# A change to a kernel

A Trainium2 kernel in Tile for eight cores. Each change is traced through the code before it is run; then its result is given, and at the end why.

## The reference

~~~python
import jax, jax.numpy as jnp
from jax import lax
import numpy as np
D_MODEL = 2048
BATCH = 1
SEQ = 1024
DEPTH = 1
D_MIX = D_MODEL
RWKV_W = D_MIX // 2
HGRN_W = D_MIX - RWKV_W
RWKV_HEAD = 64
RWKV_HEADS = RWKV_W // RWKV_HEAD
HGRN_EXPAND = 128
HGRN_HEADS = HGRN_W // HGRN_EXPAND
HGRN_DV = HGRN_W // HGRN_HEADS
DECAY_LORA = 96
A_LORA = 96
CHUNK = 64
NORM_EPS = 1e-6
LNX_EPS = 64e-5
N_RWKV_COLS = 4 * RWKV_W + DECAY_LORA + A_LORA
N_HGRN_COLS = 4 * HGRN_W
N_IN = N_RWKV_COLS + N_HGRN_COLS
kernel_name = "hymba_rwkv7_hgrn2_layer"
def rmsnorm(x, g, eps=NORM_EPS):
    xf = x.astype(jnp.float32)
    y = xf * lax.rsqrt(jnp.mean(xf * xf, axis=-1, keepdims=True) + eps)
    return (y * g.astype(jnp.float32)).astype(x.dtype)
def token_shift(p):
    return jnp.pad(p[:, :-1], ((0, 0), (1, 0), (0, 0)))
def rwkv7_mix(pr, mu, w0, w2, a0, a2, k_k, k_a, r_k, lnx_w, lnx_b):
    B, T, _ = pr.shape
    H, N = RWKV_HEADS, RWKV_HEAD
    pm = pr + mu * (token_shift(pr) - pr)
    idx = np.cumsum([RWKV_W, RWKV_W, RWKV_W, RWKV_W, DECAY_LORA])
    r, k, v, gate, wd, ad = jnp.split(pm, idx, axis=-1)
    w_log = -jax.nn.softplus(-(w0 + jnp.tanh(wd) @ w2)) - 0.5
    decay = jnp.exp(-jnp.exp(w_log))
    a = jax.nn.sigmoid(a0 + ad @ a2)
    kk = (k * k_k).reshape(B, T, H, N)
    kk = kk / jnp.maximum(jnp.linalg.norm(kk, axis=-1, keepdims=True), 1e-12)
    k = k * (1.0 + (a - 1.0) * k_a)
    hs = lambda z: z.reshape(B, T, H, N)
    r4, k4, v4, d4, a4 = hs(r), hs(k), hs(v), hs(decay), hs(a)
    avec = -kk
    bvec = kk * a4
    def step(S, inp):
        rt, wt, kt, vt, at, bt = inp
        Sa = jnp.einsum('bhvk,bhk->bhv', S, at)
        S = S * wt[:, :, None, :] + Sa[..., None] * bt[:, :, None, :] + vt[..., None] * kt[:, :, None, :]
        y = jnp.einsum('bhvk,bhk->bhv', S, rt)
        return S, y
    tm = lambda z: jnp.transpose(z, (1, 0, 2, 3))
    S0 = jnp.zeros((B, H, N, N), jnp.float32)
    _, y = lax.scan(step, S0, (tm(r4), tm(d4), tm(k4), tm(v4), tm(avec), tm(bvec)))
    y = jnp.transpose(y, (1, 0, 2, 3))
    mean = jnp.mean(y, axis=-1, keepdims=True)
    var = jnp.mean(jnp.square(y - mean), axis=-1, keepdims=True)
    y = (y - mean) * lax.rsqrt(var + LNX_EPS)
    y = y.reshape(B, T, RWKV_W) * lnx_w + lnx_b
    bonus = jnp.sum(r4 * k4 * r_k, axis=-1, keepdims=True) * v4
    y = y + bonus.reshape(B, T, RWKV_W)
    return y * jax.nn.silu(gate)
def hgrn2_mix(ph, lb, norm_g):
    B, T, _ = ph.shape
    H, DK, DV, C = HGRN_HEADS, HGRN_EXPAND, HGRN_DV, CHUNK
    nC = T // C
    q, f_raw, i, gate = jnp.split(ph, 4, axis=-1)
    f = lb + (1.0 - lb) * jax.nn.sigmoid(f_raw)
    k = 1.0 - f
    logf = jnp.log(f)
    def chunked(z, d):
        return jnp.transpose(z.reshape(B, nC, C, H, d), (1, 0, 3, 2, 4))
    qc, kc, vc = chunked(q, DK), chunked(k, DK), chunked(i, DV)
    Gc = jnp.cumsum(chunked(logf, DK), axis=-2)
    causal = (jnp.arange(C)[:, None] >= jnp.arange(C)[None, :])[None, None, :, :, None]
    def step(S, inp):
        qt, kt, vt, Gt = inp
        G_last = Gt[:, :, -1, :]
        inter = jnp.einsum('bhtk,bhkv->bhtv', qt * jnp.exp(Gt), S)
        Dlt = Gt[:, :, :, None, :] - Gt[:, :, None, :, :]
        E = jnp.where(causal, jnp.exp(jnp.where(causal, Dlt, 0.0)), 0.0)
        A = jnp.einsum('bhtk,bhsk,bhtsk->bhts', qt, kt, E)
        intra = jnp.einsum('bhts,bhsv->bhtv', A, vt)
        kdec = kt * jnp.exp(G_last[:, :, None, :] - Gt)
        S = S * jnp.exp(G_last)[..., None] + jnp.einsum('bhsk,bhsv->bhkv', kdec, vt)
        return S, inter + intra
    S0 = jnp.zeros((B, H, DK, DV), jnp.float32)
    _, o = lax.scan(step, S0, (qc, kc, vc, Gc))
    o = jnp.transpose(o, (1, 0, 3, 2, 4)).reshape(B, T, H, DV)
    o = o * lax.rsqrt(jnp.mean(o * o, axis=-1, keepdims=True) + NORM_EPS)
    o = o.reshape(B, T, HGRN_W) * norm_g
    return o * jax.nn.silu(gate)
def setup_float32(seed: int = 0) -> dict:
    key = jax.random.key(0)
    ks = jax.random.split(key, 20)
    f32 = jnp.float32
    nrm = lambda k, s, sc: (jax.random.normal(k, s, f32) * sc)
    return {
        "x": nrm(ks[0], (BATCH, SEQ, D_MODEL), 1.0),
        "norm_g": 1.0 + nrm(ks[1], (DEPTH, D_MODEL), 0.02),
        "w_in": nrm(ks[2], (DEPTH, D_MODEL, N_IN), D_MODEL ** -0.5),
        "mu": jax.random.uniform(ks[3], (DEPTH, N_RWKV_COLS), f32, 0.0, 1.0),
        "w0": jax.random.uniform(ks[4], (DEPTH, RWKV_W), f32, -4.0, 0.0),
        "w2": nrm(ks[5], (DEPTH, DECAY_LORA, RWKV_W), 0.1),
        "a0": nrm(ks[6], (DEPTH, RWKV_W), 0.1),
        "a2": nrm(ks[7], (DEPTH, A_LORA, RWKV_W), 0.1),
        "k_k": 0.85 + nrm(ks[8], (DEPTH, RWKV_W), 0.02),
        "k_a": 1.0 + nrm(ks[9], (DEPTH, RWKV_W), 0.02),
        "r_k": nrm(ks[10], (DEPTH, RWKV_HEADS, RWKV_HEAD), 0.1),
        "lnx_w": 1.0 + nrm(ks[11], (DEPTH, RWKV_W), 0.02),
        "lnx_b": nrm(ks[12], (DEPTH, RWKV_W), 0.01),
        "hgrn_norm_g": 1.0 + nrm(ks[13], (DEPTH, HGRN_W), 0.02),
        "lb_param": nrm(ks[14], (DEPTH + 1, HGRN_W), 0.1),
        "w_out": nrm(ks[15], (DEPTH, D_MIX, D_MODEL), D_MIX ** -0.5),
        "final_g": 1.0 + nrm(ks[16], (D_MODEL,), 0.02),
    }
def reference_float32(x, norm_g, w_in, mu, w0, w2, a0, a2, k_k, k_a, r_k, lnx_w, lnx_b,
              hgrn_norm_g, lb_param, w_out, final_g):
    f32 = jnp.float32
    lbs = jnp.cumsum(jax.nn.softmax(lb_param.astype(f32), axis=0), axis=0)
    h = x
    for l in range(DEPTH):
        hn = rmsnorm(h, norm_g[l])
        p = (hn @ w_in[l]).astype(f32)
        pr, ph = p[..., :N_RWKV_COLS], p[..., N_RWKV_COLS:]
        y_r = rwkv7_mix(pr, mu[l].astype(f32), w0[l].astype(f32), w2[l].astype(f32),
                        a0[l].astype(f32), a2[l].astype(f32), k_k[l].astype(f32),
                        k_a[l].astype(f32), r_k[l].astype(f32), lnx_w[l].astype(f32),
                        lnx_b[l].astype(f32))
        y_h = hgrn2_mix(ph, lbs[l], hgrn_norm_g[l].astype(f32))
        y = jnp.concatenate([y_r, y_h], axis=-1).astype(h.dtype)
        h = h + y @ w_out[l]
    return rmsnorm(h, final_g)
_first_inputs = setup_float32
def setup_float32(seed=0):
    import zlib
    import numpy as np
    out = dict(_first_inputs(seed))
    spreads = {}
    factors = {'a0': 4.554,
     'k_k': 8.0,
     'k_a': 8.0,
     'lnx_w': 8.0,
     'lnx_b': 8.0,
     'hgrn_norm_g': 7.459,
     'final_g': 2.899}
    for name, (base, spread) in spreads.items():
        noise = np.random.default_rng([zlib.crc32(name.encode()), seed]).standard_normal(out[name].shape)
        drawn = base * np.exp(spread * noise) if base else spread * noise
        out[name] = __import__('jax').numpy.asarray(drawn.astype(out[name].dtype))
    for name, factor in factors.items():
        out[name] = (out[name] * factor).astype(out[name].dtype)
    return out
_narrow_inputs = setup_float32
def setup_float32(seed=0):
    out = dict(_narrow_inputs(seed))
    wider = {'k_k': 11.39,
     'k_a': 3.76,
     'lnx_w': 5.09,
     'lnx_b': 10.34,
     'hgrn_norm_g': 4.25,
     'final_g': 3.26}
    for name, times in wider.items():
        mean = out[name].mean()
        out[name] = (mean + times * (out[name] - mean)).astype(out[name].dtype)
    return out
_drawn_inputs = setup_float32
def setup_float32(seed=0):
    import zlib
    import numpy as np
    out = dict(_drawn_inputs(seed))
    spreads = {}
    factors = {}
    for name, (base, spread) in spreads.items():
        noise = np.random.default_rng([zlib.crc32(name.encode()), seed]).standard_normal(out[name].shape)
        drawn = base * np.exp(spread * noise) if base else spread * noise
        out[name] = __import__('jax').numpy.asarray(drawn.astype(out[name].dtype))
    for name, factor in factors.items():
        out[name] = (out[name] * factor).astype(out[name].dtype)
    return out
def setup_inputs():
    return {k: jnp.asarray(v).astype(jnp.bfloat16) for k, v in setup_float32(0).items()}
def reference(**inputs):
    out = reference_float32(**{k: v.astype(jnp.float32) for k, v in inputs.items()})
    return jax.tree.map(lambda v: v.astype(jnp.bfloat16), out)
~~~

## The kernel

This version passes the check below. Parts that the changes do not touch are left out, as marked.

~~~python
from contextlib import ExitStack
from concourse import mybir
import concourse.bass as bass
from concourse.libnrt import (
    PhysicalAddress,
    get_dma_mask_from_physical,
    logical_to_physical_core_id,
)
from concourse.kernels.custom_comms.mesh import (
    tile_mesh_allgather_device,
    tile_mesh_alltoall_device,
)
F32 = mybir.dt.float32
BF = mybir.dt.bfloat16
AF = mybir.ActivationFunctionType
OP = mybir.AluOpType
RG = [list(range(8))]
ALL = ("core_a", "core_b", "hbm")
RK_COLS = 4096 + 192
NORM_EPS = 1e-6
LNX_EPS = 64e-5
C_W = 0.6065306597126334
# ... lines 23 to 38 left out
def kernel(tc, ins, outs):
    nc = tc.nc
    V, A, G, T, S = nc.vector, nc.scalar, nc.gpsimd, nc.tensor, nc.sync
# ... lines 42 to 44 left out
    NS = mybir.DependencyInfo(mybir.DependencyClass.NoSync, mybir.DependencyReason.SCHED_ONLY)
    SY = mybir.DependencyInfo(mybir.DependencyClass.Sync, mybir.DependencyReason.DATA)
    with ExitStack() as es:
        cp = es.enter_context(tc.sbuf_pool(name="const", bufs=1))
        pp = es.enter_context(tc.psum_pool(name="psum", bufs=1))
        def C(shape, dt, name):
            return cp.tile(shape, dt, name=name)
        def H(shape, dt, name, bufs=1, tag=None):
            return hp.tile(shape, dt, name=name, tag=tag or name, bufs=bufs)
        def P(shape, dt, name, tag):
            return pp.tile(shape, dt, name=name, tag=tag, bufs=2)
# ... lines 56 to 59 left out
        def flat(t):
            return t[:].rearrange("p a b -> p (a b)")
# ... lines 62 to 77 left out
        def load_w(j, eng=S):
            base = j * 1024 if j < 4 else RK_COLS + (j - 4) * 1024
            return eng.dma_start(out=ws[j][:], in_=w_v[:, :, bass.ds(pid * 128 + base, 128)])
        wl_i = S.dma_start(out=wl, in_=w_lo)
        tc.add_manual_dep(wl_i.ins, xl_i.ins.name, NS, reason="the tokens first")
        ws1_i = load_w(1)
        tc.add_manual_dep(ws1_i.ins, wl_i.ins.name, NS, reason="in order")
# ... lines 85 to 94 left out
        def sel(ap, pattern, base, cm, op=OP.is_ge, fill=0.0):
            return G.affine_select(ap, ap, pattern, op, fill, base=base, channel_multiplier=cm)
        def grp(ap, g, lo, hi):
            ng = 128 // g
            n = ap.shape[1] // ng
            sel(ap, [[-g, ng], [0, n]], -lo, 1)
            return sel(ap, [[g, ng], [0, n]], hi - 1, -1)
# ... lines 102 to 129 left out
        for d_, s_ in ploads[5:]:
            ld = S.dma_start(out=d_, in_=s_)
            tc.add_manual_dep(ld.ins, ws1_i.ins.name, NS, reason="in order")
# ... lines 133 to 163 left out
        for kq in range(4):
# ... lines 165 to 175 left out
            tc.add_manual_dep(i_.ins, hn_i.ins.name, NS, reason="the first half goes first")
            hn1_i = i_
        hna_t = [cp.tile([128, 8256], BF, name=f"hna{h}") for h in range(2)]
        hna0 = hna_t[0][:, 0:8192].rearrange("p (g r k j) -> p g r k j", g=2, r=8, k=16)
        hna1 = hna_t[1][:, 0:8192].rearrange("p (r g k j) -> p r g k j", r=8, g=2, k=16)
        def gather(dst, src, stream):
            tile_mesh_allgather_device(tc, dst, src, "R P F -> S P R F", replica_groups=RG, stream=stream)
# ... lines 183 to 186 left out
        tc.add_manual_dep(pml_i.ins, pt_i.ins.name, NS, reason="the tokens first")
        i_ = V.tensor_copy(par[:, 32:34], pml[:])
        tc.add_manual_dep(i_.ins, hn_i.ins.name, NS, reason="the tokens first")
# ... lines 190 to 227 left out
        def full(name, v, dt=BF):
            t = C([128, 128], dt, name)
            i_ = G.memset(t[:], v)
            tc.add_manual_dep(i_.ins, lor_i.ins.name, SY, reason="the gathers go first")
            return t
# ... lines 233 to 241 left out
        LEVELS = (2, 4, 8, 16, 32, 64)
        m_p, p1b = {}, {}
        for m in LEVELS:
            m_p[m] = C([128, 64], BF, f"m_p{m}")
            i_ = G.memset(m_p[m][:], 1.0)
            tc.add_manual_dep(i_.ins, lor_i.ins.name, SY, reason="the gathers go first")
# ... lines 248 to 251 left out
            tc.add_manual_dep(i_.ins, lor_i.ins.name, NS, reason="the norm goes first")
# ... lines 253 to 266 left out
        for j in (0, 2, 5, 6, 4, 3, 7):
            ld = load_w(j)
            tc.add_manual_dep(ld.ins, lor_i.ins.name, SY, reason="the gathers go first")
        hn1_go = G.tensor_copy(hn[0:1, 1024:1025], hn[0:1, 1024:1025])
        tc.add_manual_dep(hn1_go.ins, ld.ins.name, SY, reason="the sections go first")
        gather(hna_t[1][:, 0:8192].rearrange("p (r f) -> p r f", r=8), hn[:, 1024:2048], 3)
        scr = C([1, 1], BF, "scr")
        hn1_in = G.tensor_copy(scr[:], hna_t[1][0:1, 0:1])
        m_h = {}
        for m in (8, 4):
            m_h[m] = C([128, 128], BF, f"m_h{m}")
            ms = G.memset(m_h[m][:], 0.0)
            if m == 8:
                tc.add_manual_dep(ms.ins, lor_i.ins.name, SY, reason="the gathers go first")
            else:
                tc.add_manual_dep(ms.ins, mask_i.ins.name, NS, reason="in order")
# ... lines 283 to 286 left out
        tc.add_manual_dep(ms.ins, mask_i.ins.name, NS, reason="in order")
        grp(m_d4[:], 4, 0, 4)
        sel(m_d4[:], [[1, 128]], 0, -1)
        def pc(i):
            return par[:, i : i + 1]
        def dc(i):
            return der[:, i : i + 1]
        def firsts(r0, r1, a0, a1, e0, e1):
            return lora[:, r0:r1, a0:a1, 1 + 33 * e0 : 2 + 33 * (e1 - 1) : 33]
        def lasts(r0, r1, e0, e1):
            return lora[:, r0:r1, :, 33 * e0 : 1 + 33 * (e1 - 1) : 33]
# ... lines 298 to 318 left out
        for a_ in phase_a:
            tc.add_manual_dep(pre6.ins, a_.ins.name, NS, reason="act table order")
        exps = []
        def act(*a, **k):
            i_ = A.activation(*a, **k)
            if a[2] in (AF.Exp, AF.Ln):
                exps.append(i_)
                tc.add_manual_dep(i_.ins, pre6.ins.name, NS, reason="act table order")
            return i_
        hp = es.enter_context(tc.sbuf_pool(name="half", bufs=1, reuse_waits="tile"))
        late = [
            (wo[:], ins["w_out"][0].rearrange("(k p) c -> p k c", p=128)),
            (xres[:], x[0].rearrange("(n t) d -> t n d", t=128)[:, :, bass.ds(pid * 256, 256)]),
            (fg[:], ins["final_g"][:].unsqueeze(0).to_broadcast([128, 256])),
        ]
        for d_, s_ in late:
            ld = S.dma_start(out=d_, in_=s_)
            tc.add_manual_dep(ld.ins, hn1_in.ins.name, SY, reason="the gathers go first")
# ... lines 337 to 343 left out
        def v4(ap):
            return ap.rearrange("p (b t) -> p b t", b=4)
        def proj(h, j):
            ps = P([128, 512], F32, "proj", "proj")
            if h == 0 and j == 1:
# ... lines 349 to 353 left out
                for i_ in pw_mm:
                    tc.add_manual_dep(i_.ins, mm_i.ins.name, NS, reason="the projection goes first")
# ... lines 356 to 360 left out
        def mixed(h, j):
# ... lines 362 to 369 left out
            if first and j != 1:
                tc.add_manual_dep(cp_i.ins, phase_a[-1].ins.name, NS, reason="lora first")
# ... lines 372 to 376 left out
        def sigm(o, z):
            e_ = H([128, 512], F32, "sg", 2)
            zc = H([128, 512], BF, "tmp", 2)
            V.tensor_scalar(zc[:], z[:], -40.0, None, OP.max)
            act(e_[:], zc[:], AF.Exp, scale=-1.0)
            act(e_[:], e_[:], AF.Ln, bias=1.0)
            act(o[:], e_[:], AF.Exp, scale=-1.0)
        def tokmajor(src, dst, tag):
            pt = P([128, 4, 128], BF, "ptk", tag)
            for b in range(4):
                T.transpose(pt[:, b, :], src[:, 128 * b : 128 * b + 128], ident[:])
            act(dst, pt[:], AF.Copy)
        def rwkv(h):
            R = {}
# ... lines 391 to 461 left out
            def hs(t, hd):
                return t[:, 4 * hd : 4 * hd + 4, :]
# ... lines 464 to 472 left out
                def hc(ap, q):
                    if len(ap.shape) == 3:
                        return ap.rearrange("p i (g q m) -> p i g q m", q=2, m=m)[:, :, :, q, :]
                    return ap.rearrange("p (g q m) -> p g q m", q=2, m=m)[:, :, q, :]
                def pgm(ap):
                    return ap.rearrange("p i (g m) -> p i g m", m=m)
# ... lines 479 to 514 left out
            for b in range(4):
                for hd in range(2):
                    sl = slice(64 * hd, 64 * hd + 64)
                    T.matmul(px[:, b, sl], lhsT=ak[:, 4 * hd + b, :], rhs=vx_t[:, b, sl], start=True, stop=True)
            act(xa[:, :, 0, :], px[:], AF.Copy)
            ua = H([128, 4, 2, 128], BF, "ua", 1, "tm")
            for bb in range(2):
                pu = P([128, 2, 2, 128], F32, "pu", "inv")
                for b2 in range(2):
                    for hd in range(2):
                        b, sl = 2 * bb + b2, slice(64 * hd, 64 * hd + 64)
                        T.matmul(pu[:, b2, :, sl], lhsT=tt[:, 4 * hd + b, :], rhs=xa[:, b, :, sl], start=True, stop=True)
                act(ua[:, 2 * bb : 2 * bb + 2], pu[:], AF.Copy)
            pm = P([128, 4, 128], F32, "pm", "inv")
# ... lines 529 to 534 left out
            for hd in range(2):
                sl = slice(64 * hd, 64 * hd + 64)
                V.tensor_tensor(mbd[sl, :, sl], pm[sl, :, sl], ident[sl, sl].unsqueeze(1).to_broadcast([64, 4, 64]), OP.add)
                V.tensor_tensor(nbd[sl, :, sl], pnn[sl, :, sl], wr[sl, 2, :].unsqueeze(2).to_broadcast([64, 4, 64]), OP.mult)
            pr = P([128, 4, 128], F32, "pr", "rg")
            for b in range(4):
                for hd in range(2):
                    sl = slice(64 * hd, 64 * hd + 64)
                    T.matmul(pr[sl, b, :], lhsT=ua[:, b, 1, sl], rhs=rb[:, 4 * hd + b, :], start=True, stop=True)
            rt = H([128, 4, 128], BF, "rt", 1, "e_c")
            V.tensor_tensor(rt[:], pr[:], v4(rh[:]), OP.add)
            py = P([128, 4, 128], F32, "py", "rg")
            for b in range(4):
                for hd in range(2):
                    sl = slice(64 * hd, 64 * hd + 64)
                    T.matmul(py[sl, b, :], lhsT=ua[:, b, 0, sl], rhs=rb[:, 4 * hd + b, :], start=b == 0, stop=False, skip_group_check=True)
                    T.matmul(py[sl, b, :], lhsT=vx_t[:, b, sl], rhs=rkm[:, 4 * hd + b, :], start=False, stop=False, skip_group_check=True)
            st = state["r"]
            if h == 1:
                st0_ = H([128, 128], BF, "st", 6)
                V.tensor_scalar(st0_[:], st[:], wr[:, 0, 0:1], None, OP.mult)
                st = st0_
            for b in range(4):
                if not (h == 1 and b == 3):
                    pst = P([128, 128], F32, "pst", "inv")
                    T.matmul(pst[:], lhsT=mbd[:, b, :], rhs=st[:], start=True, stop=True)
                    stn = H([128, 128], BF, "st", 6)
                    V.scalar_tensor_tensor(stn[:], pst[:], wr[:, 2, b : b + 1], nbd[:, b, :], OP.mult, OP.add)
                T.matmul(py[:, b, :], lhsT=st[:], rhs=rt[:, b, :], start=False, stop=b == 3, skip_group_check=True)
                st = stn
            state["r"] = st
            R["py"], R["bon"] = py, bon
            return R
        def group_norm(R):
            py, bon = R["py"], R["bon"]
            yb = H([128, 512], BF, "yb", 2, "tmp")
            act(yb[:], py[:].rearrange("p b t -> p (b t)"), AF.Copy)
            pc_ = P([128, 512], F32, "pc_", "rg")
            T.matmul(pc_[:], lhsT=cen[:], rhs=yb[:], start=True, stop=True)
            ysq = H([128, 512], BF, "tmp", 2)
            act(ysq[:], pc_[:], AF.Square)
            pv = P([128, 512], F32, "pv", "rg")
            T.matmul(pv[:], lhsT=bd64[:], rhs=ysq[:], start=True, stop=True)
            rv = H([128, 512], F32, "fr")
            act(rv[:], pv[:], AF.Ln, bias=cb[:, 1:2])
            act(rv[:], rv[:], AF.Exp, scale=-0.5)
            yn = H([128, 512], BF, "yn", 2)
            V.tensor_tensor(yn[:], pc_[:], rv[:], OP.mult)
            V.tensor_scalar(yn[:], yn[:], pc(11), pc(12), OP.mult, OP.add)
            V.tensor_tensor(yn[:], yn[:], bon[:], OP.add)
            return yn
        def gate_r(h):
            gx = mixed(h, 3)
            gs = H([128, 512], BF, "gs", 1, "e_n")
            sigm(gs, gx)
            return gx, gs
        def gate_h(h):
            pg = proj(h, 7)
            hg = H([128, 512], BF, "hgt", 1, "hq")
            act(hg[:], pg[:], AF.Copy)
            gh = H([128, 512], BF, "gh", 1, "e_p")
            sigm(gh, hg)
            return hg, gh
        def fill(am, mask, ps):
            V.copy_predicated(am[:], mask[:].bitcast(mybir.dt.uint16).unsqueeze(1).to_broadcast([128, 4, 128]), ps[:])
        def hgrn(h):
            pf = proj(h, 5)
            fe = H([128, 512], F32, "fe")
            act(fe[:], pf[:], AF.Relu, bias=cb[:, 3:4])
            act(fe[:], fe[:], AF.Exp, scale=-1.0, bias=cb[:, 3:4])
            fs_ = H([128, 512], F32, "f32b")
            act(fs_[:], fe[:], AF.Ln, bias=1.0)
            act(fs_[:], fs_[:], AF.Exp, scale=-1.0)
            hk = H([128, 512], BF, "hk")
            V.scalar_tensor_tensor(hk[:], fe[:], dc(13), fs_[:], OP.mult, OP.mult)
            act(fs_[:], fs_[:], AF.Ln, scale=dc(13), bias=dc(14))
            gg = H([128, 512], F32, "gg")
            V.tensor_tensor_scan(gg[:], scm2[:].rearrange("p b t -> p (b t)"), fs_[:], 0.0, OP.mult, OP.add)
            g4 = v4(gg[:])
            kd = H([128, 512], BF, "kd")
            for b in range(4):
                act(kd[:, 128 * b : 128 * b + 128], gg[:, 128 * b : 128 * b + 128], AF.Exp, scale=-1.0, bias=gg[:, 128 * b + 127 : 128 * b + 128])
            V.tensor_tensor(kd[:], kd[:], hk[:], OP.mult)
            kd_t = H([128, 4, 128], BF, "kd_t")
            tokmajor(kd, kd_t[:], "hg")
            egc = H([128, 4], F32, "egc")
            act(egc[:], g4[:, :, 127], AF.Exp)
            pi = proj(h, 6)
            hv = H([128, 512], BF, "hv")
            act(hv[:], pi[:], AF.Copy)
            hv_t = H([128, 4, 128], BF, "hv_t")
            tokmajor(hv, hv_t[:], "hg")
            pks = P([128, 4, 128], F32, "pks", "hg")
            for b in range(4):
                T.matmul(pks[:, b, :], lhsT=kd_t[:, b, :], rhs=hv_t[:, b, :], start=True, stop=True)
            hsb = H([128, 4, 128], BF, "hsb")
            V.tensor_copy(hsb[:, 0, :], hs_f[:])
            for b in range(4):
                if h == 0 or b < 3:
                    V.scalar_tensor_tensor(hs_f[:], hs_f[:], egc[:, b : b + 1], pks[:, b, :], OP.mult, OP.add)
                if b < 3:
                    G.tensor_copy(hsb[:, b + 1, :], hs_f[:])
            pqr = proj(h, 4)
            hq = H([128, 512], BF, "hq")
            act(hq[:], pqr[:], AF.Copy)
            q0 = H([128, 512], BF, "q0")
            act(q0[:], gg[:], AF.Exp)
            V.tensor_tensor(q0[:], q0[:], hq[:], OP.mult)
            pa1 = P([128, 4, 128], F32, "pa1", "hg")
            T.matmul(pa1[:], lhsT=zer[:], rhs=hq[:], start=True, stop=False, skip_group_check=True)
            for m in (64, 32, 16, 8, 4):
                ng = 512 // (2 * m)
                def sp(t, q):
                    return t[:].rearrange("p (g q m) -> p g q m", q=2, m=m)[:, :, q, :]
                dd = H([128, 512], F32, "dd", 3)
                gvw = gg[:].rearrange("p (g w) -> p g w", w=2 * m)
                G.tensor_tensor(
                    dd[:].rearrange("p (g w) -> p g w", w=2 * m), gvw, gvw[:, :, m - 1 : m].to_broadcast([128, ng, 2 * m]), OP.subtract
                )
                ee = H([128, 512], BF, "ee", 7)
                act(sp(ee, 0), sp(dd, 0), AF.Exp, scale=-1.0)
                act(sp(ee, 1), sp(dd, 1), AF.Exp)
                V.tensor_tensor(sp(ee, 0), sp(ee, 0), sp(hk, 0), OP.mult)
                V.tensor_tensor(sp(ee, 1), sp(ee, 1), sp(hq, 1), OP.mult)
                if m >= 16:
                    for b in range(4):
                        for g in range(64 // m):
                            o = 2 * m * g
                            T.matmul(
                                pa1[o : o + m, b, o + m : o + 2 * m],
                                lhsT=ee[:, 128 * b + o : 128 * b + o + m],
                                rhs=ee[:, 128 * b + o + m : 128 * b + o + 2 * m],
                                start=False, stop=(m == 16 and b == 3 and g == 3), skip_group_check=True,
                            )
                    if m == 16:
                        am = H([128, 4, 128], BF, "am")
                        act(am[:], pa1[:], AF.Copy)
                else:
                    pl_ = P([128, 4, 128], F32, "plv", "hg")
                    for b in range(4):
                        eb = ee[:, 128 * b : 128 * b + 128]
                        T.matmul(pl_[:, b, :], lhsT=eb, rhs=eb, start=True, stop=True)
                    fill(am, m_h[m], pl_)
            d4 = H([128, 512], F32, "dd", 3)
            gv4 = gg[:].rearrange("p (g w) -> p g w", w=4)
            G.tensor_tensor(d4[:].rearrange("p (g w) -> p g w", w=4), gv4, gv4[:, :, 1:2].to_broadcast([128, 128, 4]), OP.subtract)
            qd = H([128, 512], BF, "ee", 7)
            kdd = H([128, 512], BF, "ee", 7)
            act(qd[:], d4[:], AF.Exp)
            act(kdd[:], d4[:], AF.Exp, scale=-1.0)
            V.tensor_tensor(qd[:], qd[:], hq[:], OP.mult)
            V.tensor_tensor(kdd[:], kdd[:], hk[:], OP.mult)
            pd = P([128, 4, 128], F32, "plv", "hg")
            for b in range(4):
                sl = slice(128 * b, 128 * b + 128)
                T.matmul(pd[:, b, :], lhsT=kdd[:, sl], rhs=qd[:, sl], start=True, stop=True)
            fill(am, m_d4, pd)
            po = P([128, 4, 128], F32, "po", "hg")
            for b in range(4):
                T.matmul(po[:, b, :], lhsT=hsb[:, b, :], rhs=q0[:, 128 * b : 128 * b + 128], start=True, stop=False)
                T.matmul(po[:, b, :], lhsT=hv_t[:, b, :], rhs=am[:, b, :], start=False, stop=True)
            osq = H([128, 512], BF, "osq", 7, "ee")
            act(osq[:], po[:].rearrange("p b t -> p (b t)"), AF.Square)
            pms = P([128, 512], F32, "pms", "hg")
            T.matmul(pms[:], lhsT=on128[:], rhs=osq[:], start=True, stop=True)
            rm = H([128, 512], F32, "fe")
            act(rm[:], pms[:], AF.Ln, bias=cb[:, 2:3])
            act(rm[:], rm[:], AF.Exp, scale=-0.5)
            on = H([128, 512], BF, "on", 2)
            V.scalar_tensor_tensor(on[:], po[:].rearrange("p b t -> p (b t)"), pc(13), rm[:], OP.mult, OP.mult)
            return on
        yrt = {}
        for ty in range(2):
            yrt[0, ty, 0] = yr0[:, 4096 * ty : 4096 * ty + 4096].rearrange("p (r t) -> p r t", r=8)
        for (ty, u), j in (((0, 0), 1), ((0, 1), 0), ((1, 0), 2), ((1, 1), 5)):
            yrt[1, ty, u] = flat(ws[j]).rearrange("p (r t) -> p r t", r=8)
        def exchange(h, ty, y, g):
            V.tensor_tensor(y[:], y[:], g[0][:], OP.mult)
            V.tensor_tensor(y[:], y[:], g[1][:], OP.mult)
            if h == 0:
                gather(yrt[0, ty, 0], y[:], ty)
            else:
                for u in range(2):
                    gather(yrt[1, ty, u], y[:, 256 * u : 256 * u + 256], 4 + 2 * ty + u)
        last = {}
        def after(eng, i_):
            if eng in last:
                tc.add_manual_dep(i_.ins, last[eng].ins.name, NS, reason="order of the output stage")
            last[eng] = i_
        def part(n, ps, ty):
            for k in range(8 * ty, 8 * ty + 8):
                if n < 4:
                    l_ = yrt[0, ty, 0][:, k % 8, 128 * n : 128 * n + 128]
                else:
                    l_ = yrt[1, ty, (n - 4) // 2][:, k % 8, 128 * (n % 2) : 128 * (n % 2) + 128]
                i_ = T.matmul(ps, lhsT=l_, rhs=wo[:, k, :], start=k == 0, stop=k == 15)
                if n > 4 and k % 8 == 0:
                    tc.add_manual_dep(i_.ins, last["t"].ins.name, NS, reason="one piece after another")
            last["t"] = i_
        opp = {}
        def first_type(n):
            opp[n] = P([128, 256], F32, "oproj", "inv" if n in (3, 6, 7) else "proj")
            part(n, opp[n], 0)
        def outproj(n):
            if n < 4:
                first_type(n)
            part(n, opp[n], 1)
            ob = H([128, 258], BF, "ob", 4)
            hs = H([128, 256], F32, "hs", 2)
            after("v", V.tensor_tensor(hs[:], opp[n][:], xres[:, n, :], OP.add))
            hsq = H([128, 256], BF, "hsq", 2)
            after("a", act(hsq[:], hs[:], AF.Square, accum_out=ob[:, 256:258].bitcast(F32)))
            after("v", V.tensor_tensor(ob[:, 0:256], hs[:], fg[:], OP.mult))
            obs[n] = ob[:]
        obs = {}
        oas = [hna_t[n // 4][:, 2064 * (n % 4) : 2064 * (n % 4) + 2064].rearrange("p (r c) -> p r c", r=8) for n in range(8)]
        def home(pieces, also=()):
            for n in pieces:
                V.memset(oas[n][:, :, 256:258], 0.0)
            if pieces[-1] == 7:
                for t in hna_t:
                    V.memset(t[:, 8192:8256], 0.0)
            return tc.collective(replica_groups=RG, shared_outs=[*also, *(oas[m] for m in pieces)], sems=len(pieces) + len(also), stream=("home", pieces[0]))
        def send_home(cc, all_, pieces):
            sems = [cc.sems[all_.index(m)] for m in pieces]
            for arm in tc.SwitchCoreId([mybir.EngineType.Pool]):
                r, node = arm.logical % 8, arm.node_id_4
                phys = [logical_to_physical_core_id(arm.logical - r + i, node) for i in range(8)]
                masks = [get_dma_mask_from_physical(p, phys[0]) for p in phys]
                dest = PhysicalAddress.from_phys(phys[0], node_id=node)
                for m, sem in zip(pieces, sems):
                    cc.remote_dma(
                        oas[m].bitcast(F32)[:, r, :], obs[m].bitcast(F32), remote_sem=sem,
                        dma_engine_mask=masks[r], pid=dest.pnc, routing_id=dest.rid,
                    )
                if r == 0:
                    for m, sem in zip(pieces, sems):
                        cc.wait_inc(sem, sum(k.bit_count() for k in masks), acquire=[oas[m].bitcast(F32)])
        srs = {}
        def stats(n):
            sr = srs[n] = H([128, 2], F32, "sr", 4)
            after("v", V.reduce_sum(sr[:, 0:1], oas[n][:, :, 256:258].bitcast(F32).rearrange("p r o -> p (r o)"), axis=mybir.AxisListType.X))
            after("a", act(sr[:, 1:2], sr[:, 0:1], AF.Ln, scale=1.0 / 2048, bias=cb[:, 2:3]))
            after("a", act(sr[:, 1:2], sr[:, 1:2], AF.Exp, scale=-0.5))
        def write(n):
            ov = oas[n][:, :, 0:256]
            after("v", V.tensor_scalar(ov, ov, srs[n][:, 1:2], None, OP.mult))
            return S.dma_start(out=out[0, 128 * n : 128 * n + 128, :].rearrange("t (r c) -> t r c", r=8), in_=ov)
        def last_gate():
            gz = H([128, 512], BF, "gs", 1, "e_n")
            for u in range(2):
                sl = slice(256 * u, 256 * u + 256)
                ps = P([128, 256], F32, "ph", "rg")
                for k in range(16):
                    T.matmul(ps[:], lhsT=ws[7][:, k, :], rhs=hna1[:, 4 * u : 4 * u + 4, :, k, :], start=k == 0, stop=k == 15)
                zc = H([128, 256], BF, "tmp", 2)
                V.tensor_scalar(zc[:], ps[:], -40.0, None, OP.max)
                e_ = H([128, 256], F32, "sg", 2)
                act(e_[:], zc[:], AF.Exp, scale=-1.0)
                act(e_[:], e_[:], AF.Ln, bias=1.0)
                act(e_[:], e_[:], AF.Exp, scale=-1.0)
                V.tensor_tensor(gz[:, sl], e_[:], ps[:], OP.mult)
            return gz
        R0 = rwkv(0)
        o0 = hgrn(0)
        exchange(0, 0, group_norm(R0), gate_r(0))
        exchange(0, 1, o0, gate_h(0))
        R1 = rwkv(1)
        o1 = hgrn(1)
        exchange(1, 0, group_norm(R1), gate_r(1))
        outproj(0)
        outproj(1)
        with home([0, 1]) as cc:
            send_home(cc, [0, 1], [0, 1])
        gz = last_gate()
        stats(0)
        write(0)
        late = [2, 3, 4, 5, 6, 7]
        with home(late, [yrt[1, 1, 0], yrt[1, 1, 1]]) as cc:
            for u in range(2):
                sl = slice(256 * u, 256 * u + 256)
                after("v", V.tensor_tensor(o1[:, sl], o1[:, sl], gz[:, sl], OP.mult))
                inc = cc.remote_dma_broadcast_einops(yrt[1, 1, u], o1[:, sl], remote_sem=cc.sems[6 + u], repeat="R P F -> S P R F")
                cc.wait_inc(cc.sems[6 + u], inc, acquire=[yrt[1, 1, u]])
            outproj(2)
            outproj(3)
            send_home(cc, late, [2, 3])
            stats(1)
            write(1)
            for n in (4, 5):
                first_type(n)
            outproj(4)
            outproj(5)
            send_home(cc, late, [4, 5])
            for n in (2, 3):
                stats(n)
                write(n)
            for n in (6, 7):
                first_type(n)
            outproj(6)
            stats(4)
            write(4)
            outproj(7)
            send_home(cc, late, [6, 7])
        for n in range(5, 8):
            stats(n)
            write(n)
~~~

## The check

Each version is built for the chip and then run in the instruction-level simulator with its race detector on. The run must end, and the outputs must be finite and agree with the reference within bounds. A version can fail by a data race, a semaphore race, a deadlock, NaN or inf, wrong values, a read of memory that it has not written, or a refusal by the build. The simulator fills memory that was never written with NaN and refuses most reads of bytes that still belong to an earlier tile. Tile gives a tile its slot at its first write; tiles of one tag take their slots in the order in which the code first writes them, while other ready work may be reordered; a deadlock over slots is found when the kernel is built. The race detector takes semaphore waits and drains, with what follows from them, as order. Queue order serves between TensorE's matmuls and transposes, except in the row-tile case below; on another engine it does not order a compute instruction's write after an earlier compute instruction's read, whatever the distance. It also counts as data races, when nothing orders them, two engines on one PSUM bank and 32-partition quadrant, reads included; two matmuls from different row tiles of one tiling mode into one bank and quadrant; and two Pool instructions in which different Q7 cores both read or both write the same 16 partitions, the cores being counted from each operand's start partition. A wait on an engine's compute instruction covers its earlier compute instructions. Most reads of SBUF or PSUM bytes last written under another tensor's name are refused, padding included.

## Change 1, to the kernel above

~~~diff
--- before.py
+++ after.py
@@ -804,38 +804,42 @@
         exchange(1, 0, group_norm(R1), gate_r(1))
         outproj(0)
         outproj(1)
-        with home([0, 1]) as cc:
-            send_home(cc, [0, 1], [0, 1])
-        gz = last_gate()
-        stats(0)
-        write(0)
-        late = [2, 3, 4, 5, 6, 7]
-        with home(late, [yrt[1, 1, 0], yrt[1, 1, 1]]) as cc:
+        early = [0, 1, 2, 3]
+        with home(early, [yrt[1, 1, 0], yrt[1, 1, 1]]) as cc:
+            send_home(cc, early, [0, 1])
+            gz = last_gate()
+            stats(0)
+            write(0)
             for u in range(2):
                 sl = slice(256 * u, 256 * u + 256)
                 after("v", V.tensor_tensor(o1[:, sl], o1[:, sl], gz[:, sl], OP.mult))
-                inc = cc.remote_dma_broadcast_einops(yrt[1, 1, u], o1[:, sl], remote_sem=cc.sems[6 + u], repeat="R P F -> S P R F")
-                cc.wait_inc(cc.sems[6 + u], inc, acquire=[yrt[1, 1, u]])
+                inc = cc.remote_dma_broadcast_einops(yrt[1, 1, u], o1[:, sl], remote_sem=cc.sems[4 + u], repeat="R P F -> S P R F")
+                cc.wait_inc(cc.sems[4 + u], inc, acquire=[yrt[1, 1, u]])
+            stats(1)
             outproj(2)
+            write(1)
             outproj(3)
-            send_home(cc, late, [2, 3])
-            stats(1)
-            write(1)
+            send_home(cc, early, [2, 3])
+        late = [4, 5, 6, 7]
+        with home(late) as cc:
             for n in (4, 5):
                 first_type(n)
             outproj(4)
             outproj(5)
             send_home(cc, late, [4, 5])
-            for n in (2, 3):
-                stats(n)
-                write(n)
             for n in (6, 7):
                 first_type(n)
+            stats(2)
+            stats(3)
+            write(2)
             outproj(6)
-            stats(4)
-            write(4)
             outproj(7)
             send_home(cc, late, [6, 7])
-        for n in range(5, 8):
+        write(3)
+        stats(4)
+        stats(5)
+        write(4)
+        write(5)
+        for n in range(6, 8):
             stats(n)
             write(n)
~~~

### Trace

1. The diff, in order.
- `early = [0, 1, 2, 3]` with `home(early, [yrt[1,1,0], yrt[1,1,1]])` replaces `home([0, 1])`. It touches oas 0..3, all in `hna_t[0]`, plus ws[2] and ws[5] as shared outs, with 6 semaphores.
- `last_gate()`, `stats(0)` and `write(0)` move inside that block.
- The broadcast semaphores change from `6 + u` to `4 + u`.
- `stats(1)` and `write(1)` now surround `outproj(2)`. `send_home(cc, early, [2, 3])` uses the early semaphores.
- `late = [4, 5, 6, 7]` with `home(late)` has 4 semaphores and no `also`.
- `stats` and `write` of pieces 2 to 5 shift later. They use tag `sr` (4 slots) and the `after` chains on V and A.

2. Semaphore indices. The count is `sems=len(pieces) + len(also)`: early 4 + 2 = 6, late 4 + 0 = 4. `send_home` takes `cc.sems[all_.index(m)]`, which is 0..3 for early pieces 0..3 and 0..3 for late pieces 4..7. The broadcasts use 4 and 5. In the old code there were 6 pieces, so 6 and 7. No index is shared or out of range. The stream names are `("home", 0)` and `("home", 4)`, which differ. Closed.

3. Does opening ws[2] and ws[5] before `last_gate` hurt it? `last_gate` reads `lhsT=ws[7][:, k, :]` and `hna1`, which lies in `hna_t[1]`. The early memsets `V.memset(oas[n][:, :, 256:258], 0.0)` for n = 0..3 are in `hna_t[n // 4]` = `hna_t[0]`. The printed `proj(1, 5)` read of ws[5] comes earlier in code; the use of ws[2] is inside `mixed`, partly left out. The late memsets into `hna_t[1]` still come after `last_gate` in code. Closed by `hna_t[n // 4]`.

4. Can a wait cycle form? Core 0 is the destination (`phys[0]`, `if r == 0`). Its V, in `stats(0)`, needs every core's send of pieces 0 and 1. Those sends precede anything that needs core 0's gate broadcast. The broadcast waits need each core's `o1`, which needs only its own V, A and T work. `stats(1)` on V before `outproj(2)` also needs only the first sends. `stats(2)` needs the sends of 2 and 3, which every core issues before the late block. No back edge appears.

5. Slots. `sr` has 4: pieces 0..3 fill them, piece 4 takes the slot of 0, whose reader `write(0)` is earlier, and piece 5 takes that of 1, whose reader `write(1)` is earlier. `ob` has 4: `obs[4]` follows the send of `obs[0]`. PSUM `oproj` keeps its tags and order: 2 on proj, 3 on inv, 4 and 5 on proj, 6 and 7 on inv. 4 and 5 replace 1 and 2 on the two proj slots, whose readers in `outproj(1)` and `outproj(2)` are earlier. Closed.

6. The conditional in `home`: `if pieces[-1] == 7: for t in hna_t: V.memset(t[:, 8192:8256], 0.0)`. Which pieces own these columns? `oas[n]` is `2064 * (n % 4)` to `+2064`. For n = 3 that is 6192..8256 of `hna_t[0]`; for n = 7 the same columns of `hna_t[1]`. With rows of 258, r = 7 of either starts at 6192 + 1806 = 7998. So columns 8192..8255 are c = 194..257 of r = 7: 62 value columns and both columns of the fp32 statistic.

7. When did this memset run before? In the old code pieces 2..7 opened together, so it ran before any send of piece 3. Now `home(early)` has `pieces[-1] == 3` and skips it. Is an unwritten read possible there? The tail is not covered by the gather (0:8192). The memset of 256:258 covers only 8254:8256. On core 0 the remote write of r = 7 fills 7998..8255. On other cores no remote piece arrives, but `stats(3)` and `write(3)` come after `home(late)`, whose memset fills the tail. So no unwritten read follows.

8. What does the late memset do on core 0? The code order is `outproj(3)`, `send_home(cc, early, [2, 3])` with `cc.wait_inc(sem, ..., acquire=[oas[m].bitcast(F32)])` for m = 2 and 3, then `home(late)`. There `pieces[-1]` is 7, so both halves of the loop run, including `hna_t[0][:, 8192:8256]`. That overlaps the acquired `oas[3]`, and Tile tracks write-after-write on the tile, so the memset follows the arrival of core 7's piece rather than racing it. It sets c = 194..257 of r = 7 to zero after the data landed. No later transfer rewrites `oas[3]`: `late` sends only 4..7.

9. Consequences in numbers. `stats(3)` is in code after the memset and reads `oas[3][:, :, 256:258].bitcast(F32)`: eight sums per row, with the eighth now 0.0. The mean square loses about one eighth, so the scale in `srs[3]` is about sqrt(8/7) = 1.07 times too large for tokens 384..511. `write(3)` then multiplies `ov`, in which output columns 7·256 + 194 = 1986 to 2047 are zero. All of it is finite: Ln takes seven positive sums plus eps.

10. The other pieces: the tail of `hna_t[1]` is zeroed before piece 7 is sent, as intended, and 0..2 do not reach column 8192 (piece 2 ends at 6192). `write(0)` to `write(2)` are unaffected. Within `write(3)`, the V scaling and the S store are ordered by the tile's dependencies.

11. Weighing. Semaphores, slots and the wait order close. One fault is certain on every schedule: the tail memset, keyed on the last piece being 7, now lands after piece 3 was received, and it erases 62 output columns and one partial sum for 128 tokens. A race is less likely, since `acquire` and the dependency put the memset after the arrival. The forecast is finite wrong values in rows 384..511.

Verdict before the run: it gives wrong values (chance of passing: 4 in 100).

### Result

The version gave wrong values.

~~~text
AssertionError: relative error 6.563996e-02 > 2e-2
assert 0.06563995878928555 < 0.02
~~~

## Trying a fix

Steps 8 and 9 found it: zeroing 62 of 2048 columns and rescaling by 1.07 in 128 of 1024 rows predicts a relative error near 0.066; the message gives 6.563996e-02. Each `home` must clear only the tail of the half whose last piece it opens, before its collective.

~~~diff
--- before.py
+++ after.py
@@ -752,7 +752,6 @@
             for n in pieces:
                 V.memset(oas[n][:, :, 256:258], 0.0)
-            if pieces[-1] == 7:
-                for t in hna_t:
-                    V.memset(t[:, 8192:8256], 0.0)
+            if pieces[-1] in (3, 7):
+                V.memset(hna_t[pieces[-1] // 4][:, 8192:8256], 0.0)
             return tc.collective(replica_groups=RG, shared_outs=[*also, *(oas[m] for m in pieces)], sems=len(pieces) + len(also), stream=("home", pieces[0]))
         def send_home(cc, all_, pieces):
~~~

`home(early)` now clears the tail of `hna_t[0]` before piece 3 may arrive, and `home(late)` clears only that of `hna_t[1]` before piece 7. Cores other than 0 still read written bytes. The early memset stands beside the memsets of columns 256:258 and is ordered before the remote writes in the same way. Semaphores, slots and totals do not change. What remains is a race or an ordering fault, which seems unlikely. Chance of passing: 93 in 100.

The patched version passed the check.

The run confirms that clearing each tail at the opening of its own half removes the wrong values, in the simulator only, as the patched version was not run on a chip. It cures the fault, adds no order and gives up nothing of the change. One word of the cause is too strong: "must clear only the tail of the half". Clearing both tails in `home(early)` would also precede the sends of pieces 3 and 7.

## Why change 1 failed

A clearing must precede the data that lands on its bytes. On the core with `r == 0`, `acquire=` of `oas[3]` makes the later memset wait for the arrival, so it erases landed data without a race. `late` was safe before, as it held 2 to 7 and opened before piece 3 was sent. A chip would run the same ordered overwrite (not run). The rule comes from the code and the settled meaning of `acquire=`.

The trace in hindsight. The forecast was right, by the right cause: step 8 decided it, after steps 6 and 7.

Step 4 is false twice. "needs every core's send of pieces 0 and 1": `oas[0]` is acquired on its own semaphore, so `stats(0)` waits only for the sends of piece 0. "which needs only its own V, A and T work": the multiply of `o1` goes through `after("v", ...)` behind `write(0)`, which on the core with `r == 0` waits for all eight cores' pieces 0. Its sentence that `stats(2)` "needs the sends of 2 and 3" is loose rather than false. `stats(2)` reads only piece 2, but in this version the tail memset of `home(late)` stands ahead of it in the code on the same engine and waits for piece 3. None of these waits makes a cycle, since the sends come earlier.

Step 3 leaned on `mixed`, partly left out. The slot doubts were settled when the kernel was built; the pass of the patched version settles the semaphore doubts for the simulator only.

To carry over. When one collective is split in two or its pieces are regrouped, recheck each clearing keyed on a particular piece: every buffer it clears must still be cleared before that buffer's data is sent.
